# A change to a kernel

A Trainium2 kernel in raw Bass. Each change is traced through the code before it is run; then its result is given, and at the end why.

## The inputs

From the reference program:

~~~python
D_MODEL = 1024
BATCH = 1
SEQ = 128
DEPTH = 2
DEC_BATCH = 1
DEC_SEQ = 512
PAST_LEN = 128
GRID_W = 64
HEAD_DIM = 64
ATTN_WIDTH = D_MODEL // 2
ATTN_HEADS = ATTN_WIDTH // HEAD_DIM
ATTN_KV_HEADS = ATTN_HEADS // 4
ATTN_GROUP = ATTN_HEADS // ATTN_KV_HEADS
KV_WIDTH = ATTN_KV_HEADS * HEAD_DIM
HG_WIDTH = D_MODEL // 4
HG_DK = 64
HG_DV = 64
HG_HEADS = HG_WIDTH // HG_DK
FT_WIDTH = D_MODEL // 4
FT_CH = 64
FT_GROUPS = FT_WIDTH // FT_CH
MIX_WIDTH = ATTN_WIDTH + HG_WIDTH + FT_WIDTH
IN_WIDTH = ATTN_WIDTH + 2 * KV_WIDTH + 5 * HG_WIDTH + FT_WIDTH
IN_SPLITS = (
    ATTN_WIDTH,
    ATTN_WIDTH + KV_WIDTH,
    ATTN_WIDTH + 2 * KV_WIDTH,
    ATTN_WIDTH + 2 * KV_WIDTH + HG_WIDTH,
    ATTN_WIDTH + 2 * KV_WIDTH + 2 * HG_WIDTH,
    ATTN_WIDTH + 2 * KV_WIDTH + 3 * HG_WIDTH,
    ATTN_WIDTH + 2 * KV_WIDTH + 4 * HG_WIDTH,
    ATTN_WIDTH + 2 * KV_WIDTH + 5 * HG_WIDTH,
)
N_GROUPS = 4
EXPERTS_PER_GROUP = 4
N_EXPERTS = N_GROUPS * EXPERTS_PER_GROUP
~~~

The reference program's inputs, by name, type and shape:

~~~text
x_prompt: float32 [1, 128, 1024]
x_sample: float32 [1, 512, 1024]
cache_k: float32 [1, 2, 128, 2, 64]
cache_v: float32 [1, 2, 128, 2, 64]
state_fwd: float32 [1, 2, 4, 64, 64]
state_bwd: float32 [1, 2, 4, 64, 64]
c: float32 [1, 1024]
c_ctx: float32 [1024]
w_ada: float32 [2, 1024, 6144]
b_ada: float32 [2, 6144]
norm1_w: float32 [2, 1024]
norm2_w: float32 [2, 1024]
w_in: float32 [2, 1024, 2304]
q_norm_w: float32 [2, 64]
k_norm_w: float32 [2, 64]
hg_lb: float32 [2, 2, 256]
hg_norm_w: float32 [2, 64]
w_ft: float32 [2, 4, 64, 64]
w_out: float32 [2, 1024, 1024]
w_gr: float32 [2, 1024, 4]
b_gr: float32 [2, 4]
w_er: float32 [2, 1024, 16]
b_er: float32 [2, 16]
w_gate: float32 [2, 16, 1024, 256]
w_up: float32 [2, 16, 1024, 256]
w_down: float32 [2, 16, 256, 1024]
~~~

## The kernel

This version passes the check below. Parts that the changes do not touch are left out, as marked.

~~~python
from contextlib import ExitStack
import concourse.bass as bass
from concourse import mybir
ALU = mybir.AluOpType
ACT = mybir.ActivationFunctionType
AX_X = mybir.AxisListType.X
F32 = mybir.dt.float32
F32R = mybir.dt.float32r
I32 = mybir.dt.int32
U8 = mybir.dt.uint8
P = 128
D = 1024
KC = D // P
DEPTH = 2
NP, NS = 128, 512
TOK = NP + NS
TT = TOK // P
GROUPS = ((0, 0, NP), (1, NP, TOK))
HD = 64
CH = 64
NCH = TOK // CH
PROMPT_CH = NP // CH
HALVES = (32, 16, 8, 4, 2, 1)
NE, TOPK = 16, 2
NEG, EPG = 4, 4
DE = 256
MT = (TOPK * TOK + NE * (P - 1)) // P
SLOTS = MT * P
EPS = 1e-6
IN_W = 2304
BIG = 3.0e38
C_Q, C_K, C_HQ, C_HF, C_HG, C_FT = 0, 4, 5, 7, 11, 13
MIX = (0, 1, 2, 3, 11, 12, 13, 14)
RING = 5
ADA_HALF, IN_ITEMS, OUT_ITEMS = 12, 9, 4
IN_ORDER = (4, 5, 3, 7, 2, 0, 1, 8, 6)
def expert_items(l):
    s = []
    for i in range(MT + 1):
        s += [("gate", l, i), ("up", l, i)] if i < MT else []
        s += [("down", l, i - 1)] if i >= 1 else []
    return s
def weight_stream():
    s = []
    for l in range(DEPTH):
# ... lines 46 to 52 left out
        if l + 1 < DEPTH:
            s += [("ada", l + 1, ADA_HALF + i) for i in range(ADA_HALF)]
    return s
STREAM = weight_stream()
ITEM = {item: n for n, item in enumerate(STREAM)}
WB = 4
XB = 4
REST_BY = {("gate", 0): "dve", ("gate", 1): "pool", ("up", 0): "dve", ("up", 1): "dve", ("down", 0): "pool", ("down", 1): "dve"}
UNITS = [(k, l, j, h) for l in range(DEPTH) for k, _, j in expert_items(l) for h in range(2)]
UNIT = {u: n for n, u in enumerate(UNITS)}
REST_COUNT = {}
for _n, _u in enumerate(UNITS):
    REST_COUNT[_u] = 1 + sum(REST_BY[v[0], v[3]] == REST_BY[_u[0], _u[3]] for v in UNITS[:_n])
ADA_AT = (5, 7, 9, 10, 11, ADA_HALF)
PA_COND, PA_N1, PA_N2, PA_QN, PA_KN, PA_HN, PA_LB, PA_ROWS = 0, 16, 32, 48, 50, 52, 54, 62
PB0 = 64
NU = 8 * TT
N_PARAM_DMAS = 12
CONSTS = ("ident", "blockones", "ones", "rot", "tri", "dft64", "cosT", "sinT",
          "dft_s", "dft_p", "lvl", "restart", "tileno")
def shape_constants():
    import numpy as np
    c = {}
    c["ident"] = np.eye(P, dtype=np.float32)
    bo = np.zeros((P, P), np.float32)
    bo[:64, :64] = 1
    bo[64:, 64:] = 1
    c["blockones"] = bo
    c["ones"] = np.ones((P, P), np.float32)
    rot = np.zeros((P, P), np.float32)
    for m in range(P):
        if m % 32 < 16:
            rot[m + 16, m] = -1.0
        else:
            rot[m - 16, m] = 1.0
    c["rot"] = rot
    c["tri"] = np.triu(np.ones((P, P), np.float32), 1)
    k = np.arange(64)
    th = 2 * np.pi * ((k[:, None] * k[None, :]) % 64) / 64
    d64 = np.zeros((P, 2, P), np.float32)
    for b in range(2):
        d64[64 * b:64 * b + 64, 0, 64 * b:64 * b + 64] = np.cos(th)
        d64[64 * b:64 * b + 64, 1, 64 * b:64 * b + 64] = -np.sin(th)
    c["dft64"] = d64
    half = 32
    inv = (1.0 / (np.float32(10000.0) ** (np.arange(0, half, 2, dtype=np.float32) / np.float32(half)))).astype(np.float32)
    t = np.arange(NS)
    row, col = (t // 64).astype(np.float32), (t % 64).astype(np.float32)
    cosT, sinT = np.zeros((P, NS), np.float32), np.zeros((P, NS), np.float32)
    for p in range(P):
        d = p % 64
        ang = ((row if d < 32 else col) * inv[d % 16]).astype(np.float32)
        cosT[p], sinT[p] = np.cos(ang), np.sin(ang)
    c["cosT"], c["sinT"] = cosT, sinT
    def dft(n):
        i = np.arange(n)
        a = 2 * np.pi * ((i[:, None] * i[None, :]) % n) / n
        s = 1.0 / np.sqrt(n * 64.0)
        both = np.stack([np.cos(a) * s, np.sin(a) * s], 0)
        return both.reshape(2, n // P, P, n).transpose(2, 0, 1, 3).astype(np.float32).copy()
    c["dft_s"], c["dft_p"] = dft(NS), dft(NP)
    lvl = np.zeros((P, 2, len(HALVES), P), np.float32)
    s, q = np.arange(P)[:, None], np.arange(P)[None, :]
    for i, m in enumerate(HALVES):
        same = (s // (2 * m)) == (q // (2 * m))
        lvl[:, 0, i] = same & (s % (2 * m) < m) & (q % (2 * m) >= m)
        lvl[:, 1, i] = same & (s % (2 * m) >= m) & (q % (2 * m) < m)
    c["lvl"] = lvl
    c["restart"] = np.broadcast_to((np.arange(TOK) % CH != 0).astype(np.float32), (P, TOK)).copy()
    tn = np.zeros((P, 64), np.float32)
    tn[:, 0:MT] = np.arange(MT)
    tn[:, 32:36] = np.arange(4)
    tn[:, 40:40 + TT] = np.arange(TT)[None] * P + np.arange(P)[:, None]
    c["tileno"] = tn
    return c
def chunk_order(d):
    way = 1 if d == 0 else -1
    return list(range(PROMPT_CH))[::way] + list(range(PROMPT_CH, NCH))[::way]
def nth(l, n, i, ways=2):
    return l * ((n + ways - 1 - i % ways) // ways) + i // ways + 1
def all_of(eng, sems, l, n, each):
    for i in range(2):
        eng.wait_ge(sems[i], each * nth(l, n, n - 1 if (n - 1) % 2 == i else n - 2))
def _proj_unit(u):
    i, j = IN_ORDER[u // 2], u % 2
    def pair(ps):
        return ps[:, 1024 * (u % 2):1024 * (u % 2) + 1024]
    if (i, j) == (2, 1):
        return lambda pT, v, t, ps: (v[:, :, :], pair(ps)[:, 0:TOK].rearrange("p (t e) -> p t e", t=TT))
    if (i, j) == (6, 0):
        return lambda pT, v, t, ps: (t[:, 0:4, :], pair(ps).rearrange("p (t e) -> p t e", t=4))
    if (i, j) == (6, 1):
        return lambda pT, v, t, ps: (t[:, 4, :], pair(ps)[:, 0:256])
    c = 2 * i + j - (0 if i < 3 else 1 if i < 6 else 3)
    return lambda pT, v, t, ps: (pT[:, c, :], pair(ps)[:, 0:TOK])
PROJ_EVAC = [_proj_unit(u) for u in range(18)]
AFTER = {1: ("gate", 0), 2: ("gate", 1), 3: ("gate", 2), 4: ("gate", 3), 6: ("silu", 0), 7: ("silu", 1),
         8: ("silu", 2), 9: ("silu", 3), 10: ("qk", 0), 12: ("qk", 1), 13: ("qk", 2), 14: ("qk", 3), 15: ("qk", 4),
         16: ("qk", 5)}
QK_CHUNKS = (4, 0, 1, 2, 3)
GATE_CHUNKS = (5, 6, 11, 12)
PBUF = (4, 5, 8)
def build_program(nc, A, C, outs):
    y_prompt, y_sample, o_ck, o_cv, o_sf, o_sb = outs
    ctx = ExitStack()
    with ctx:
        def sb(name, shape, dt=F32):
            return ctx.enter_context(nc.sbuf_tensor(name, shape, dt))
        def sem(name):
            return ctx.enter_context(nc.semaphore(name))
        K = {n: sb("c_" + n, list(C[n].shape), U8 if n == "lvl" else F32) for n in CONSTS}
        ident, blockones, ones, rot, tri = (K[n] for n in ("ident", "blockones", "ones", "rot", "tri"))
# ... lines 165 to 167 left out
        hT_flat = hT[:, :, :].rearrange("p k t -> p (k t)")
# ... lines 169 to 172 left out
        i_tok = sb("i_tok", [P, TT, 256])
# ... lines 174 to 192 left out
        scr_at = nc.sbuf_base
        scr = sb("scr", [P, 12, TOK])
        scr_flat = scr[:, :, :].rearrange("p k t -> p (k t)")
        st = sb("st", [P, 3, 8])
        kout = scr[:, 11, 0:P]
        lgt = scr[0:NEG + NE, 5, :]
        rt = scr_flat[:, 6144:6844]
        slot_i = sb("slot_i", [P, TT, TOPK], I32)
        slot_tok = sb("slot_tok", [P, MT], I32)
        tile_e = sb("tile_e", [P, 32], I32)
        wgt = sb("wgt", [P, TT, TOPK])
        S = hT_flat[:, 0:9 * P].rearrange("p (n v) -> p n v", v=P)
        aT = hT_flat[:, 1280:2560].rearrange("p (n v) -> p n v", v=P)
        kz = hT_flat[:, 2560:2560 + 4 * TOK].rearrange("p (b h t) -> p b h t", b=2, h=2)
        lvl_f = pT_flat[:, 0:2 * len(HALVES) * P].rearrange("p (d i t) -> p d i t", d=2, t=P)
        rows = pT_flat[:, 2048:2304].rearrange("p (a b) -> p a b", a=2)
        ck_row = pT_flat[:, 2304:2304 + DEPTH * P].rearrange("p (l t) -> p l t", l=DEPTH)
        slot_row = i_tok[:, :, :].rearrange("p t e -> p (t e)").rearrange("p (i s) -> p i s", s=P)
        slot_tile = v_tok[:, :, :].rearrange("p t e -> p (t e)")[:, 0:TT * TOPK * MT].rearrange("p (i j) -> p i j", j=MT)
        xg = pT_flat[:, 0:XB * D].rearrange("p (b d) -> p b d", b=XB)
        sg = pT_flat[:, 4096:4608].rearrange("p (b f) -> p b f", b=2)
        hid = pT_flat[:, 4608:5120].rearrange("p (b f) -> p b f", b=2)
        yb = pT_flat[:, 5632:7680].rearrange("p (b d) -> p b d", b=2)
# ... lines 216 to 218 left out
        ps = ctx.enter_context(nc.psum_tensor("ps", [P, 8 * 512], F32))
# ... lines 220 to 223 left out
        def bank(b, n=512, off=0):
            return ps[:, b * 512 + off:b * 512 + off + n]
        h_dram = nc.dram_tensor("h_rows", (TOK, D), F32).ap()
        y_dram = nc.dram_tensor("y_rows", (SLOTS, D), F32).ap()
# ... lines 228 to 236 left out
        nsq = sem("nsq"); nsum = sem("nsum"); nrs = sem("nrs"); nscaled = sem("nscaled"); h_ok = sem("h_ok")
        proj_ps = sem("proj_ps"); proj_act = sem("proj_act"); proj_dve = sem("proj_dve")
        qsq = sem("qsq"); qsum = sem("qsum"); qrs = sem("qrs"); qnorm = sem("qnorm")
        qrot = sem("qrot"); qcos = sem("qcos"); qk_ok = sem("qk_ok")
        ck_ps = sem("ck_ps"); ck_sb = sem("ck_sb"); cache_out = sem("cache_out"); ko_sb = sem("ko_sb"); rt_e = sem("rt_e")
        sc_ps = sem("sc_ps"); sc_max = sem("sc_max"); sc_exp = sem("sc_exp"); sc_norm = sem("sc_norm")
        pt_ps = sem("pt_ps"); pt_sb = sem("pt_sb"); av_ps = sem("av_ps"); av_sb = sem("av_sb")
        sl_e = sem("sl_e"); sl_ok = sem("sl_ok")
        gt_in = sem("gt_in"); gt_e = sem("gt_e"); gt_den = sem("gt_den"); gt_ln = sem("gt_ln"); gt_ok = sem("gt_ok")
        dk_d = sem("dk_d"); dk_e = sem("dk_e"); dk_ok = sem("dk_ok")
        lv_d = sem("lv_d"); lv_e = sem("lv_e"); lv_ok = sem("lv_ok")
        g_ps = sem("g_ps"); kz_zero = sem("kz_zero"); dg_in = sem("dg_in"); g_used = sem("g_used"); s_ok = sem("s_ok")
        inter_ps = sem("inter_ps"); intra_ps = sem("intra_ps")
        on_sq = sem("on_sq"); on_sum = sem("on_sum"); on_rs = sem("on_rs"); on_ok = sem("on_ok")
        state_out = sem("state_out")
        f_ab = sem("f_ab"); f_abs = sem("f_abs"); f_z = sem("f_z"); f_zs = sem("f_zs"); f_o = sem("f_o"); f_os = sem("f_os")
        op_ps = sem("op_ps"); x_mid = sem("x_mid")
        lgt_ps = sem("lgt_ps"); lgt_sb = sem("lgt_sb"); lg_ps = sem("lg_ps"); lg_sb = sem("lg_sb"); rt_m = sem("rt_m"); rk_ps = sem("rk_ps"); rt_ok = sem("rt_ok")
        hr_ps = sem("hr_ps"); hr_sb = sem("hr_sb"); hr_out = [sem(f"hr_out{i}") for i in range(2)]
        tb_in = sem("tb_in"); tb_ps = sem("tb_ps"); tb_ok = sem("tb_ok")
        xg_in = [sem(f"xg_in{i}") for i in range(XB)]; xg_ps = sem("xg_ps"); xg_sb = sem("xg_sb")
# ... lines 258 to 263 left out
        N_CONST = len(CONSTS) - 1
        def item_dmas(n):
            kind, l, i = STREAM[n]
            return 4 if kind == "in" and IN_ORDER[i] < 2 else 3 if kind == "out" else 1
# ... lines 268 to 271 left out
        def free_slot(eng, n):
            kind, l, i = STREAM[n]
            if kind == "ada":
                eng.wait_ge(ada_ps, l * 2 * ADA_HALF + i + 1)
            elif kind == "in":
                eng.wait_ge(proj_ps, 2 * (l * IN_ITEMS + i + 1))
            elif kind == "out":
                eng.wait_ge(op_ps, 2 * (l * OUT_ITEMS + i + 1))
            else:
                for h in range(2):
                    eng.wait_ge(w_lo[REST_BY[kind, h]], REST_COUNT[kind, l, i, h])
        def multiplied(eng, kind, l, i):
            eng.wait_ge(w_used, UNIT[kind, l, i, 1] + 1)
        def unit_parts(kind, l, i, h):
            return slot(ITEM[kind, l, i])[:, 1024 * h:1024 * h + 1024], w_split[UNIT[kind, l, i, h] % WB]
        def rest(eng, engine, name, kind, l, i, h):
            src, dst = unit_parts(kind, l, i, h)
            eng.wait_ge(w_hi, UNIT[kind, l, i, h] + 1)
            engine.tensor_tensor(dst[:, 1, :], src, dst[:, 0, :], ALU.subtract).then_inc(w_lo[name], 1)
        def slot(n):
            return ring[:, n % RING, :]
        def x_whole(eng, l):
            if l == 0:
                eng.wait_ge(xt_act, 3)
                eng.wait_ge(xt_dve, 2)
            else:
                eng.wait_ge(x_new, KC * TT * l)
        block = ctx.enter_context(nc.Block())
        @block.sync
        def _(sp):
# ... lines 302 to 306 left out
            def next_item(n):
                if n >= RING:
                    free_slot(sp, n - RING)
                return slot(n), slot_in[n % RING]
            experts = [None, None]
            for n, (kind, l, i) in enumerate(STREAM):
# ... lines 313 to 316 left out
                elif kind == "in":
                    w_in = A["w_in"][l].rearrange("(k p) n -> p k n", p=P)
                    c0 = IN_ORDER[i]
                    if c0 < 2:
                        view = dst.rearrange("p (k c b j) -> p k c b j", k=KC, c=2, b=2)
                        for b in range(2):
                            for c in range(2):
                                at = 256 * b + 128 * c0 + 64 * c
                                sp.dma_start(view[:, :, c, b, :], w_in[:, :, at:at + 64]).then_inc(s, 16)
                    else:
                        sp.dma_start(cols, w_in[:, :, 256 * c0:256 * c0 + 256]).then_inc(s, 16)
# ... lines 328 to 349 left out
        def _(pool):
            steps = [0]
            def seq(ins):
                steps[0] += 1
                ins.then_inc(pool_step, 1)
                pool.wait_ge(pool_step, steps[0])
            nc.gpsimd.memset(wft[:], 0.0).then_inc(zero_done, 1)
            nc.gpsimd.memset(s_init[:], 0.0).then_inc(zero_done, 1)
            nc.gpsimd.memset(eps_t[:], EPS).then_inc(zero_done, 1)
            pool.wait_ge(zero_done, 3)
            for l in range(DEPTH):
# ... lines 361 to 368 left out
                pool.dma_start(br[0:1, l, NEG:], A["b_er"][l:l + 1]).then_inc(late_in, 16)
            pool.wait_ge(consts_in, 16 * N_CONST)
            for l in range(DEPTH):
                for i, c in enumerate(QK_CHUNKS):
                    n = l * 5 + i
                    pool.wait_ge(qnorm, n + 1)
                    if n >= 2:
                        pool.wait_ge(qk_ok, n - 1)
                    nc.gpsimd.tensor_tensor(scr[:, 2 + i % 2, 0:NS], pT[:, c, NP:], K["cosT"][:], ALU.mult).then_inc(qcos, 1)
                pool.wait_ge(proj_ps, 18 * (l + 1))
                nc.gpsimd.memset(hT_flat[:, 2560:], 0.0).then_inc(kz_zero, 1)
                for p in range(2):
                    for d in range(2):
                        u = (l * 2 + p) * 2 + d
                        if p == 0 and d == 0:
                            pool.wait_ge(gt_ok, 4 * l + 4)
                            pool.wait_ge(qk_ok, 5 * (l + 1))
                        b = pT[:, C_HF + 2 * d + p, :]
                        for i, m in enumerate(HALVES):
                            if i == 2:
                                if u % 4 == 0:
                                    pool.wait_ge(pt_ps, NU * (l + 1))
                                    pool.wait_ge(sl_ok, 4 * (l + 1))
                                if u >= 1:
                                    pool.wait_ge(g_ps, 9 * (u - 1) + 3)
                                nc.gpsimd.tensor_tensor(scr[:, 4, :], pT[:, C_HQ + p, :], decayed[:, 2 * d + p, :],
                                                        ALU.mult).then_inc(dg_in, 1)
                            n = u * 6 + i
                            if n >= 2:
                                pool.wait_ge(lv_ok, 3 * (n - 1))
                            bv = b.rearrange("p (n m) -> p n m", m=2 * m)
                            dv = scr[:, 2 + i % 2, :].rearrange("p (n m) -> p n m", m=2 * m)
                            nb = TOK // (2 * m)
                            if d == 0:
                                ref = bv[:, :, m - 1:m].to_broadcast([P, nb, m])
                                q, k = slice(m, 2 * m), slice(0, m)
                            else:
                                ref = bv[:, :, m:m + 1].to_broadcast([P, nb, m])
                                q, k = slice(0, m), slice(m, 2 * m)
                            nc.gpsimd.tensor_tensor(dv[:, :, q], bv[:, :, q], ref, ALU.subtract).then_inc(lv_d, 1)
                            nc.gpsimd.tensor_tensor(dv[:, :, k], ref, bv[:, :, k], ALU.subtract).then_inc(lv_d, 1)
                pool.wait_ge(tb_ok, l + 1)
                all_of(pool, hr_out, l, TT, 16)
                def gather(j):
                    if j >= XB:
                        pool.wait_ge(xg_ps, l * MT + j - XB + 1)
                    pool.indirect_dma_start(xg[:, j % XB, :], None, h_dram,
                                            bass.IndirectOffsetOnAxis(ap=slot_tok[:, j:j + 1], axis=0)).then_inc(xg_in[j % XB], 16)
# ... lines 417 to 441 left out
        def _(act):
            steps = [0]
            def seq(ins):
                steps[0] += 1
                ins.then_inc(act_step, 1)
                act.wait_ge(act_step, steps[0])
            def A_(out, in_, f, **kw):
                return nc.scalar.activation(out, in_, f, **kw)
            r0 = rows[:, 0, :]
            n_par = 0
            for src, at, cnt in (("c_ctx", PA_COND, 8), ("c", PA_COND + 8, 8)):
                v = A[src] if src == "c_ctx" else A[src][0]
                act.dma_start(r0[at:at + cnt, :], v.rearrange("(k p) -> k p", p=P)).then_inc(params_in, 16)
                n_par += 1
            for src, at in (("norm1_w", PA_N1), ("norm2_w", PA_N2)):
                act.dma_start(r0[at:at + 16, :], A[src].rearrange("l (k p) -> (l k) p", p=P)).then_inc(params_in, 16)
                n_par += 1
            for src, at in (("q_norm_w", PA_QN), ("k_norm_w", PA_KN), ("hg_norm_w", PA_HN)):
                for b in range(2):
                    act.dma_start(r0[at:at + 2, 64 * b:64 * b + 64], A[src]).then_inc(params_in, 16)
                    n_par += 1
            act.dma_start(r0[PA_LB:PA_LB + 8, :], A["hg_lb"].rearrange("l d (k p) -> (l d k) p", p=P)).then_inc(params_in, 16)
# ... lines 464 to 498 left out
            def ada(l, half, first=0, end=ADA_HALF):
                for i in range(first, end):
                    n = (2 * l + half) * ADA_HALF + i
                    act.wait_ge(ada_ps, n + 1)
                    if n >= 2:
                        act.wait_ge(ada_tr, n - 1)
                    A_(mrow[:, i % 2, :], bank(4 + i % 2, 256)[0:2, :], ACT.Copy).then_inc(ada_sb, 1)
            def evacuated(l, u):
                act.wait_ge(proj_act if u % 2 == 0 else proj_dve, 9 * l + u // 2 + 1)
            def gate(l, i):
                n = 4 * l + i
                act.wait_ge(gt_in, 2 * (n + 1))
                for j in range(2):
                    A_(scr[:, 2 + j, :], scr[:, 4 + j, :], ACT.Exp).then_inc(gt_e, 1)
                act.wait_ge(gt_den, n + 1)
                A_(scr[:, 6, :], scr[:, 7, :], ACT.Ln).then_inc(gt_ln, 1)
                if l > 0:
                    A_(scr[:, 8, :], scr[:, 9, :], ACT.Ln).then_inc(gt_ln, 1)
            def silu(l, i):
                n = 4 * l + i
                if n >= 2:
                    act.wait_ge(sl_ok, n - 1)
                evacuated(l, 4 + i)
                A_(scr[:, i % 2, :], pT[:, GATE_CHUNKS[i], :], ACT.Exp, scale=-1.0).then_inc(sl_e, 1)
# ... lines 523 to 537 left out
            for l in range(DEPTH):
# ... lines 539 to 542 left out
                for u in range(18):
                    if u % 2 == 0:
                        act.wait_ge(proj_ps, 18 * l + u + 1)
                        dst, src = PROJ_EVAC[u](pT, v_tok, i_tok, ps)
                        A_(dst, src, ACT.Copy).then_inc(proj_act, 1)
# ... lines 548 to 575 left out
                for p in range(2):
                    for d in range(2):
                        u = (l * 2 + p) * 2 + d
                        act.wait_ge(gt_ok, 4 * l + 4)
                        if u >= 1:
                            act.wait_ge(dk_ok, 2 * u)
                            act.wait_ge(s_ok, 8 * u)
                        A_(scr[:, 8, :], pT[:, C_HF + 2 * d + p, :], ACT.Exp).then_inc(dk_e, 1)
                        act.wait_ge(dk_d, u + 1)
                        A_(scr[:, 10, :], scr[:, 10, :], ACT.Exp).then_inc(dk_e, 1)
                        for i in range(6):
                            n = u * 6 + i
                            act.wait_ge(lv_d, 2 * (n + 1))
                            A_(scr[:, 2 + i % 2, :], scr[:, 2 + i % 2, :], ACT.Exp).then_inc(lv_e, 1)
                        act.wait_ge(s_ok, 8 * (u + 1))
                        for h in range(2):
                            hs = slice(64 * h, 64 * h + 64)
                            act.dma_start((o_sf, o_sb)[d][0, l, 2 * p + h], S[hs, 1, hs]).then_inc(state_out, 16)
                    n = 2 * l + p
                    act.wait_ge(intra_ps, 2 * n + 2)
                    r = scr[:, 0, :]
                    A_(r, ps[:, 3072:3072 + TOK], ACT.Square).then_inc(on_sq, 1)
                    act.wait_ge(on_sum, n + 1)
                    seq(A_(r, ps[:, 0:TOK], ACT.Ln, scale=1.0 / HD, bias=eps_t[:, 0:1]))
# ... lines 600 to 606 left out
                act.wait_ge(lgt_ps, l + 1)
                A_(lgt, ps[0:NEG + NE, 0:TOK], ACT.Copy).then_inc(lgt_sb, 1)
                for t in range(TT):
                    n = l * TT + t
# ... lines 611 to 623 left out
                def rounded(kind, i, h):
                    u = UNIT[kind, l, i, h]
                    src, dst = unit_parts(kind, l, i, h)
                    if h == 0:
                        act.wait_ge(slot_in[ITEM[kind, l, i] % RING], landed[ITEM[kind, l, i]])
                    if u >= WB:
                        act.wait_ge(w_used, u - WB + 1)
                    A_(dst[:, 0, :], src, ACT.Copy).then_inc(w_hi, 1)
# ... lines 632 to 666 left out
                def weigh(t):
                    act.wait_ge(y_in[t % 2], 32 * nth(l, TT, t))
                    A_(y1[:, t % 2, :], y1[:, t % 2, :], ACT.Copy, scale=wgt[:, t, 0:1]).then_inc(y_w, 1)
                def output(t):
                    act.wait_ge(fin_ps, t + 1)
                    A_(xrow[:, t, :], ps[:, 2048 + 1024 * (t % 2):2048 + 1024 * (t % 2) + D], ACT.Copy).then_inc(fin_sb, 1)
                    act.wait_ge(fin_sb, t + 1)
                    dst = y_prompt[0] if t == 0 else y_sample[0, (t - 1) * P:t * P, :]
                    act.dma_start(dst, xrow[:, t, :]).then_inc(fin_out, 16)
# ... lines 676 to 690 left out
        def _(dve):
            steps = [0]
            V = nc.vector
            def seq(ins):
                steps[0] += 1
                ins.then_inc(dve_step, 1)
                dve.wait_ge(dve_step, steps[0])
# ... lines 698 to 723 left out
            def norm(l, which):
                n0 = (l * 2 + which) * KC
                dve.wait_ge(nrs, 2 * l + which + 1)
                rs = scr[:, 2, :]
                for k in range(KC):
                    for g, a, b in GROUPS:
                        r = rs[:, NS:] if g == 0 else rs[:, 0:NS]
                        V.scalar_tensor_tensor(hT[:, k, a:b], xT[:, k, a:b], amul[:, l, which, k, g:g + 1], r,
                                               ALU.mult, ALU.mult).then_inc(nscaled, 1)
            def modulations(l, half):
                dve.wait_ge(ada_tr, (2 * l + half + 1) * ADA_HALF)
                at = PB0 + 48 * l + 24 * half
                bias = par[:, at:at + 24].unsqueeze(2).to_broadcast([P, 24, 2])
                seq(V.tensor_tensor(mods[:, l, 3 * half:3 * half + 3].rearrange("p s k g -> p (s k) g"),
                                    bank(7, 48).rearrange("p (n g) -> p n g", g=2), bias, ALU.add))
                at = (PA_N1, PA_N2)[half] + 8 * l
                w = par[:, at:at + 8].unsqueeze(2).to_broadcast([P, KC, 2])
                V.scalar_tensor_tensor(amul[:, l, half], mods[:, l, 3 * half + 1], 1.0, w, ALU.add, ALU.mult).then_inc(mods_ok, 1)
                dve.wait_ge(mods_ok, 2 * l + half + 1)
            def evacuated(l, u):
                dve.wait_ge(proj_act if u % 2 == 0 else proj_dve, 9 * l + u // 2 + 1)
            def silu(l, i):
                c, n, e = GATE_CHUNKS[i], 4 * l + i, scr[:, i % 2, :]
                dve.wait_ge(sl_e, n + 1)
                seq(V.tensor_scalar(e, e, 1.0, None, ALU.add))
                seq(V.reciprocal(e, e))
                V.tensor_tensor(pT[:, c, :], pT[:, c, :], e, ALU.mult).then_inc(sl_ok, 1)
# ... lines 751 to 792 left out
            for l in range(DEPTH):
# ... lines 794 to 797 left out
                for u in range(18):
                    if u % 2 == 1:
                        dve.wait_ge(proj_ps, 18 * l + u + 1)
                        dst, src = PROJ_EVAC[u](pT, v_tok, i_tok, ps)
                        V.tensor_copy(dst, src).then_inc(proj_dve, 1)
# ... lines 803 to 827 left out
                                      bank(6 + (i - 3) % 2, P)[64 * b:64 * b + 64, :]).then_inc(av_sb, 1)
                def decay_keys(p, d):
                    u = (l * 2 + p) * 2 + d
                    end = CH - 1 if d == 0 else 0
                    bv = pT[:, C_HF + 2 * d + p, :].rearrange("p (n m) -> p n m", m=CH)
                    if u >= 1:
                        dve.wait_ge(g_ps, 9 * (u - 1) + 1)
                    V.tensor_tensor(scr[:, 10, :].rearrange("p (n m) -> p n m", m=CH),
                                    bv[:, :, end:end + 1].to_broadcast([P, NCH, CH]), bv, ALU.subtract).then_inc(dk_d, 1)
                dve.wait_ge(kz_zero, l + 1)
                decay_keys(0, 0)
                for p in range(2):
                    for d in range(2):
                        u = (l * 2 + p) * 2 + d
                        q, k = pT[:, C_HQ + p, :], decayed[:, 2 * d + p, :]
                        eb, qd, kd = scr[:, 8, :], scr[:, 9, :], scr[:, 10, :]
                        end = CH - 1 if d == 0 else 0
                        dve.wait_ge(dk_e, 2 * (u + 1))
                        V.tensor_tensor(kd, kd, k, ALU.mult).then_inc(dk_ok, 1)
# ... lines 847 to 849 left out
                        def level(i):
                            m = HALVES[i]
                            n = u * 6 + i
                            dve.wait_ge(lv_e, n + 1)
                            if n >= 2:
                                dve.wait_ge(g_ps, (n - 2) // 6 * 9 + (n - 2) % 6 + 4)
                            def halves(x, which):
                                return x.rearrange("p (n m) -> p n m", m=2 * m)[:, :, which]
                            qs, ks = (slice(m, 2 * m), slice(0, m)) if d == 0 else (slice(0, m), slice(m, 2 * m))
                            e = scr[:, 2 + i % 2, :]
                            V.tensor_tensor(halves(scr[:, 6 + i % 2, :], qs), halves(q, qs), halves(e, qs), ALU.mult).then_inc(lv_ok, 1)
                            for h in range(2):
                                hs = slice(64 * h, 64 * h + 64)
                                V.tensor_tensor(halves(kz[hs, i % 2, h, :], ks), halves(k[hs, :], ks), halves(e[hs, :], ks),
                                                ALU.mult).then_inc(lv_ok, 1)
                        g0 = u * 9
                        level(0)
                        level(1)
                        dve.wait_ge(g_ps, g0 + 1)
                        if p == 0 and d == 0:
                            dve.wait_ge(cache_out, 16 * 2 * (l + 1))
                        V.tensor_copy(scr[:, 11, :], ps[:, 1536 * ((g0) % 2):1536 * ((g0) % 2) + TOK]).then_inc(g_used, 1)
                        dve.wait_ge(g_ps, g0 + 2)
                        o = 1536 * ((g0 + 1) % 2)
                        if u >= 1:
                            dve.wait_ge(state_out, 32 * u)
                        for i, cnt in ((1, 4), (0, 5)):
                            ins = V.tensor_tensor(S[:, i::2, :], ps[:, o + 1024 * i:o + 1024 * i + cnt * P].rearrange("p (n v) -> p n v", v=P),
                                                  blockones[:].unsqueeze(1).to_broadcast([P, cnt, P]), ALU.mult)
                            if i == 1:
                                seq(ins)
                        ins.then_inc(g_used, 1)
                        dve.wait_ge(g_used, g0 + 2)
                        order = chunk_order(d)
                        def state(j):
                            ch = order[j]
                            prev = s_init[:, l, d, p, :] if j == PROMPT_CH else S[:, j - 1, :]
                            if 8 * u + j > 1:
                                dve.wait_ge(s_ok, 8 * u + j - 1)
                            V.scalar_tensor_tensor(S[:, j, :], prev, eb[:, ch * CH + end:ch * CH + end + 1], S[:, j, :],
                                                   ALU.mult, ALU.add).then_inc(s_ok, 1)
                        for i in range(7):
                            g = g0 + 2 + i
                            o = 1536 * (g % 2)
                            dve.wait_ge(g_ps, g + 1)
                            if i == 0:
                                if u >= 1:
                                    dve.wait_ge(intra_ps, u)
                                V.tensor_tensor(aT, ident[:].unsqueeze(1).to_broadcast([P, 10, P]),
                                                ps[:, o:o + 10].unsqueeze(2).to_broadcast([P, 10, P]), ALU.mult).then_inc(g_used, 1)
                            else:
                                m, n = HALVES[i - 1], CH // HALVES[i - 1]
                                qs = slice(m, 2 * m) if d == 0 else slice(0, m)
                                def queries(x):
                                    return x.rearrange("p a (n m) -> p a n m", m=2 * m)[:, :, :, qs]
                                mask = queries(K["lvl"][:, d, i - 1:i, :]).to_broadcast([P, 2 * TT, n, m])
                                dve.wait_ge(g_used, g)
                                V.copy_predicated(queries(aT), mask,
                                                  queries(ps[:, o:o + 1280].rearrange("p (a t) -> p a t", t=P))).then_inc(g_used, 1)
                            if 1 <= i <= 4:
                                level(i + 1)
# ... lines 911 to 936 left out
                R = lambda at, n: rt[:, at:at + n]
# ... lines 938 to 948 left out
                def first_max(vals, mx, onehot):
                    seq(V.tensor_reduce(mx, vals, AX_X, ALU.max))
                    seq(V.tensor_tensor(t4, vals, mx.to_broadcast([P, TT, 4]), ALU.is_lt))
                    seq(V.scalar_tensor_tensor(t4, t4, 8.0, iota4, ALU.mult, ALU.add))
                    seq(V.tensor_reduce(s5, t4, AX_X, ALU.min))
                    seq(V.tensor_tensor(onehot, iota4, s5.to_broadcast([P, TT, 4]), ALU.is_equal))
# ... lines 955 to 1086 left out
        def _(pe):
            mm = nc.tensor.matmul
            def item(n):
                pe.wait_ge(slot_in[n % RING], landed[n])
                return slot(n)
            def columns(out, lhs, rhs, parts, start, stop, **kw):
                for a, b in parts:
                    ins = mm(out[:, a:b], lhs, rhs[:, a:b], start=start, stop=stop, **kw)
                return ins
            WIDE = ((0, 512), (512, TOK))
# ... lines 1097 to 1112 left out
            def norm(l, which):
                n0 = (l * 2 + which) * KC
                for k in range(KC):
                    pe.wait_ge(nsq, n0 + k + 1)
                    sq = scr[:, k % 2, :]
                    mm(bank(5), ones[:], sq[:, NP:], start=(k == 0), stop=(k == KC - 1))
                    mm(bank(6, NP), ones[:], sq[:, 0:NP], start=(k == 0), stop=(k == KC - 1)).then_inc(nsum, 1)
            def ada(l, half, first, end):
                for i in range(first, end + (end == ADA_HALF)):
# ... lines 1122 to 1135 left out
            def output(t):
                pe.wait_ge(x_new, KC * (TT * (DEPTH - 1) + t + 1))
                if t >= 2:
                    pe.wait_ge(fin_sb, t - 1)
                if t == 0:
                    pe.wait_ge(dn_sb, MT * DEPTH)
                for k in range(KC):
                    last = nc.tensor.transpose(ps[:, 2048 + 1024 * (t % 2) + k * P:2048 + 1024 * (t % 2) + (k + 1) * P],
                                               xT[:, k, t * P:(t + 1) * P], ident[:])
                last.then_inc(fin_ps, 1)
# ... lines 1146 to 1148 left out
            for l in range(DEPTH):
# ... lines 1150 to 1154 left out
                def unit(u):
                    if u >= 2:
                        pe.wait_ge(proj_act if u % 2 == 0 else proj_dve, 9 * l + (u - 2) // 2 + 1)
                    return ps[:, 1024 * (u % 2):1024 * (u % 2) + 1024]
                def qk(i):
                    if i < 5:
                        n = l * 5 + i
                        pe.wait_ge(qsq, n + 1)
                        if i >= 1:
                            pe.wait_ge(qrs, n)
                        columns(ps[:, 3072:4096], blockones[:], scr[:, i % 2, :], WIDE, True, True).then_inc(qsum, 1)
                    if i >= 1:
                        n, c = l * 5 + i - 1, QK_CHUNKS[i - 1]
                        pe.wait_ge(qnorm, n + 1)
                        if i >= 3:
                            pe.wait_ge(qk_ok, n - 1)
                        mm(bank(4 + (i - 1) % 2), rot[:], pT[:, c, NP:], start=True, stop=True).then_inc(qrot, 1)
                for i, c0 in enumerate(IN_ORDER):
                    w = item(ITEM["in", l, i]).rearrange("p (k n) -> p k n", k=KC)
                    for j in range(2):
# ... lines 1175 to 1181 left out
                        else:
# ... lines 1183 to 1186 left out
                            for s, t in enumerate(tiles):
                                for k in range(KC):
                                    last = mm(out[:, s * width:(s + 1) * width], hT[:, k, t * P:(t + 1) * P],
                                              w[:, k, a:a + width], start=(k == 0), stop=(k == KC - 1))
                        last.then_inc(proj_ps, 1)
                        if u in AFTER and AFTER[u][0] == "qk":
                            qk(AFTER[u][1])
# ... lines 1194 to 1237 left out
                for p in range(2):
                    for d in range(2):
# ... lines 1240 to 1243 left out
                        def buffer(g):
                            if g >= 2:
                                pe.wait_ge(g_used, g - 1)
                            return ps[:, 1536 * (g % 2):1536 * (g % 2) + 1536]
                        if d == 0 and u > 0:
# ... lines 1249 to 1251 left out
                        for t in range(TT):
                            last = nc.tensor.transpose(out[:, t * P:(t + 1) * P], scr[:, 10, t * P:(t + 1) * P], ident[:])
                        last.then_inc(g_ps, 1)
                        out = buffer(g0 + 1)
                        pe.wait_ge(g_used, g0 + 1)
                        order = chunk_order(d)
                        for i in range(9):
                            t, h = order[i] // 2, slice(64 * (order[i] % 2), 64 * (order[i] % 2) + 64)
                            at = 1024 * (i % 2) + (i // 2) * P
                            last = mm(out[:, at:at + P], scr[h, 11, t * P:(t + 1) * P],
                                      i_tok[h, t, p * P:(p + 1) * P], start=True, stop=True)
                        last.then_inc(g_ps, 1)
                        for i in range(7):
                            g = g0 + 2 + i
                            out = buffer(g)
                            if i == 0:
                                pe.wait_ge(dg_in, u + 1)
                                for t in range(TT):
                                    last = mm(out[:, t:t + 6:5], scr[:, 4, t * P:(t + 1) * P], blockones[:, 0:P:64], start=True, stop=True)
                            else:
                                pe.wait_ge(lv_ok, 3 * (u * 6 + i))
                                for h in range(2):
                                    for t in range(TT):
                                        last = mm(out[:, (h * TT + t) * P:(h * TT + t + 1) * P], kz[:, (i - 1) % 2, h, t * P:(t + 1) * P],
                                                  scr[:, 6 + (i - 1) % 2, t * P:(t + 1) * P], start=True, stop=True)
                            last.then_inc(g_ps, 1)
                            if i == 5:
                                pe.wait_ge(s_ok, 8 * (u + 1))
                                pe.wait_ge(dk_ok, 2 * u + 2)
                                for j, ch in enumerate(order):
                                    if j == 0:
                                        continue
                                    state = (S[:, 0, :] if j == 1 else s_init[:, l, d, p, :] if j == PROMPT_CH
                                             else S[:, j - 1, :])
                                    last = mm(ps[:, 3072 + ch * CH:3072 + (ch + 1) * CH], state,
                                              scr[:, 9, ch * CH:(ch + 1) * CH], start=(d == 0 and ch in (1, 8)),
                                              stop=False, skip_group_check=True)
                                last.then_inc(inter_ps, 1)
                        pe.wait_ge(g_used, g0 + 9)
                        for h in range(2):
                            for t in range(TT):
                                last = mm(ps[64 * h:64 * h + 64, 3072 + t * P:3072 + (t + 1) * P],
                                          i_tok[:, t, p * P + 64 * h:p * P + 64 * h + 64], aT[:, h * TT + t, :],
                                          start=False, stop=(d == 1), skip_group_check=True)
                        last.then_inc(intra_ps, 1)
                    n = 2 * l + p
                    pe.wait_ge(on_sq, n + 1)
                    pe.wait_ge(g_used, (u + 1) * 9)
                    columns(ps[:, 0:1024], blockones[:], scr[:, 0, :], WIDE, True, True).then_inc(on_sum, 1)
                pe.wait_ge(on_ok, 2 * (l + 1))
                for p in range(2):
                    for s in range(2):
                        last = mm(bank(6, P, (2 * p + s) * P), K["dft64"][:, s, :], wft[:, l, p, :], start=True, stop=True)
                last.then_inc(f_ab, 1)
                pe.wait_ge(f_abs, l + 1)
                for p in range(2):
                    for t in range(TT):
                        last = mm(ps[:, 1536 * p + 256 * t:1536 * p + 256 * t + 256], pT[:, C_FT + p, t * P:(t + 1) * P],
                                  scr_flat[:, 256 * p:256 * p + 256], start=True, stop=True)
                    last.then_inc(f_z, 1)
# ... lines 1312 to 1376 left out
                def products(out, x, w, start, stop):
                    mm(out, x[0], w[0], start=start, stop=False)
                    mm(out, x[0], w[1], start=False, stop=False)
                    return mm(out, x[1], w[0], start=False, stop=stop)
                def unit_split(kind, i, h):
                    pe.wait_ge(w_lo[REST_BY[kind, h]], REST_COUNT[kind, l, i, h])
                    return w_split[UNIT[kind, l, i, h] % WB]
# ... lines 1384 to 1441 left out
_INS = ["x_prompt", "x_sample", "cache_k", "cache_v", "state_fwd", "state_bwd", "c", "c_ctx", "w_ada", "b_ada",
        "norm1_w", "norm2_w", "w_in", "q_norm_w", "k_norm_w", "hg_lb", "hg_norm_w", "w_ft", "w_out",
        "w_gr", "b_gr", "w_er", "b_er", "w_gate", "w_up", "w_down"]
_OUTS = [(1, NP, D), (1, NS, D), (1, DEPTH, NP, 2, HD), (1, DEPTH, NP, 2, HD), (1, DEPTH, 4, HD, HD), (1, DEPTH, 4, HD, HD)]
def kernel(**inputs):
# ... lines 1447 to 1452 left out
    for name in _INS:
        a = _np.ascontiguousarray(inputs[name])
        arrays[f"in_{name}_dram"] = a
        A[name] = nc.dram_tensor(f"in_{name}_dram", a.shape, _mybir.dt.from_np(a.dtype), kind="ExternalInput").ap()
    for name, a in shape_constants().items():
        arrays[f"const_{name}_dram"] = a
        C[name] = nc.dram_tensor(f"const_{name}_dram", a.shape, _mybir.dt.from_np(a.dtype), kind="ExternalInput").ap()
    outs = [nc.dram_tensor(f"out_{i}_dram", s, _mybir.dt.float32, kind="ExternalOutput").ap() for i, s in enumerate(_OUTS)]
# ... lines 1461 to 1464 left out
~~~

## The check

Each version is built for the chip and then run in the instruction-level simulator with its race detector on. The run must end, and the outputs must be finite and agree with the reference within bounds. A version can fail by a data race, a semaphore race, a deadlock, NaN or inf, wrong values, a read of memory that it has not written, or a refusal by the build. The simulator fills memory that was never written with NaN and refuses most reads of bytes that still belong to an earlier tile.

## Change 1, to the kernel above

~~~diff
--- before.py
+++ after.py
@@ -68,6 +68,7 @@
 PB0 = 64
 NU = 8 * TT
 N_PARAM_DMAS = 12
+HEAD_TILE = {(h, t): 4 * h + t if t < 4 else 8 + h for h in range(2) for t in range(TT)}
 CONSTS = ("ident", "blockones", "ones", "rot", "tri", "dft64", "cosT", "sinT",
           "dft_s", "dft_p", "lvl", "restart", "tileno")
 def shape_constants():
@@ -203,7 +204,7 @@
         wgt = sb("wgt", [P, TT, TOPK])
         S = hT_flat[:, 0:9 * P].rearrange("p (n v) -> p n v", v=P)
         aT = hT_flat[:, 1280:2560].rearrange("p (n v) -> p n v", v=P)
-        kz = hT_flat[:, 2560:2560 + 4 * TOK].rearrange("p (b h t) -> p b h t", b=2, h=2)
+        kk = hT_flat[:, 2560:2560 + 2 * TOK].rearrange("p (b t) -> p b t", b=2)
         lvl_f = pT_flat[:, 0:2 * len(HALVES) * P].rearrange("p (d i t) -> p d i t", d=2, t=P)
         rows = pT_flat[:, 2048:2304].rearrange("p (a b) -> p a b", a=2)
         ck_row = pT_flat[:, 2304:2304 + DEPTH * P].rearrange("p (l t) -> p l t", l=DEPTH)
@@ -245,7 +246,7 @@
         gt_in = sem("gt_in"); gt_e = sem("gt_e"); gt_den = sem("gt_den"); gt_ln = sem("gt_ln"); gt_ok = sem("gt_ok")
         dk_d = sem("dk_d"); dk_e = sem("dk_e"); dk_ok = sem("dk_ok")
         lv_d = sem("lv_d"); lv_e = sem("lv_e"); lv_ok = sem("lv_ok")
-        g_ps = sem("g_ps"); kz_zero = sem("kz_zero"); dg_in = sem("dg_in"); g_used = sem("g_used"); s_ok = sem("s_ok")
+        g_ps = sem("g_ps"); lone_ps = sem("lone_ps"); dg_in = sem("dg_in"); g_used = sem("g_used"); s_ok = sem("s_ok")
         inter_ps = sem("inter_ps"); intra_ps = sem("intra_ps")
         on_sq = sem("on_sq"); on_sum = sem("on_sum"); on_rs = sem("on_rs"); on_ok = sem("on_ok")
         state_out = sem("state_out")
@@ -375,8 +376,6 @@
                     if n >= 2:
                         pool.wait_ge(qk_ok, n - 1)
                     nc.gpsimd.tensor_tensor(scr[:, 2 + i % 2, 0:NS], pT[:, c, NP:], K["cosT"][:], ALU.mult).then_inc(qcos, 1)
-                pool.wait_ge(proj_ps, 18 * (l + 1))
-                nc.gpsimd.memset(hT_flat[:, 2560:], 0.0).then_inc(kz_zero, 1)
                 for p in range(2):
                     for d in range(2):
                         u = (l * 2 + p) * 2 + d
@@ -395,7 +394,7 @@
                                                         ALU.mult).then_inc(dg_in, 1)
                             n = u * 6 + i
                             if n >= 2:
-                                pool.wait_ge(lv_ok, 3 * (n - 1))
+                                pool.wait_ge(lv_ok, 2 * (n - 1))
                             bv = b.rearrange("p (n m) -> p n m", m=2 * m)
                             dv = scr[:, 2 + i % 2, :].rearrange("p (n m) -> p n m", m=2 * m)
                             nb = TOK // (2 * m)
@@ -834,7 +833,6 @@
                         dve.wait_ge(g_ps, 9 * (u - 1) + 1)
                     V.tensor_tensor(scr[:, 10, :].rearrange("p (n m) -> p n m", m=CH),
                                     bv[:, :, end:end + 1].to_broadcast([P, NCH, CH]), bv, ALU.subtract).then_inc(dk_d, 1)
-                dve.wait_ge(kz_zero, l + 1)
                 decay_keys(0, 0)
                 for p in range(2):
                     for d in range(2):
@@ -858,10 +856,7 @@
                             qs, ks = (slice(m, 2 * m), slice(0, m)) if d == 0 else (slice(0, m), slice(m, 2 * m))
                             e = scr[:, 2 + i % 2, :]
                             V.tensor_tensor(halves(scr[:, 6 + i % 2, :], qs), halves(q, qs), halves(e, qs), ALU.mult).then_inc(lv_ok, 1)
-                            for h in range(2):
-                                hs = slice(64 * h, 64 * h + 64)
-                                V.tensor_tensor(halves(kz[hs, i % 2, h, :], ks), halves(k[hs, :], ks), halves(e[hs, :], ks),
-                                                ALU.mult).then_inc(lv_ok, 1)
+                            V.tensor_tensor(halves(kk[:, i % 2, :], ks), halves(k, ks), halves(e, ks), ALU.mult).then_inc(lv_ok, 1)
                         g0 = u * 9
                         level(0)
                         level(1)
@@ -1267,13 +1262,20 @@
                             if i == 0:
                                 pe.wait_ge(dg_in, u + 1)
                                 for t in range(TT):
-                                    last = mm(out[:, t:t + 6:5], scr[:, 4, t * P:(t + 1) * P], blockones[:, 0:P:64], start=True, stop=True)
+                                    a0, a1 = HEAD_TILE[0, t], HEAD_TILE[1, t]
+                                    last = mm(out[:, a0:a1 + 1:a1 - a0], scr[:, 4, t * P:(t + 1) * P], blockones[:, 0:P:64], start=True, stop=True)
                             else:
-                                pe.wait_ge(lv_ok, 3 * (u * 6 + i))
-                                for h in range(2):
-                                    for t in range(TT):
-                                        last = mm(out[:, (h * TT + t) * P:(h * TT + t + 1) * P], kz[:, (i - 1) % 2, h, t * P:(t + 1) * P],
-                                                  scr[:, 6 + (i - 1) % 2, t * P:(t + 1) * P], start=True, stop=True)
+                                pe.wait_ge(lv_ok, 2 * (u * 6 + i))
+                                def scores(h, t):
+                                    hs, at = slice(64 * h, 64 * h + 64), HEAD_TILE[h, t] * P
+                                    return mm(out[:, at:at + P], kk[hs, (i - 1) % 2, t * P:(t + 1) * P],
+                                              scr[hs, 6 + (i - 1) % 2, t * P:(t + 1) * P], start=True, stop=True)
+                                scores(0, 4).then_inc(lone_ps, 1)
+                                for t in range(4):
+                                    scores(1, t)
+                                    scores(0, t)
+                                pe.wait_ge(lone_ps, u * 6 + i)
+                                last = scores(1, 4)
                             last.then_inc(g_ps, 1)
                             if i == 5:
                                 pe.wait_ge(s_ok, 8 * (u + 1))
@@ -1288,10 +1290,10 @@
                                               stop=False, skip_group_check=True)
                                 last.then_inc(inter_ps, 1)
                         pe.wait_ge(g_used, g0 + 9)
-                        for h in range(2):
-                            for t in range(TT):
+                        for t in range(TT):
+                            for h in range(2):
                                 last = mm(ps[64 * h:64 * h + 64, 3072 + t * P:3072 + (t + 1) * P],
-                                          i_tok[:, t, p * P + 64 * h:p * P + 64 * h + 64], aT[:, h * TT + t, :],
+                                          i_tok[:, t, p * P + 64 * h:p * P + 64 * h + 64], aT[:, HEAD_TILE[h, t], :],
                                           start=False, stop=(d == 1), skip_group_check=True)
                         last.then_inc(intra_ps, 1)
                     n = 2 * l + p
~~~

### Trace

1. The hunks, in order.
- `HEAD_TILE`: new map (h, t) to a slot of 128 columns in the PSUM buffer and in `aT`.
- `kz` (per head, `hT_flat` 2560..5120) becomes `kk` (both heads, 2560..3840).
- Semaphore `kz_zero` is removed, `lone_ps` is added.
- Pool: `wait_ge(proj_ps, 18 * (l + 1))` and the memset of `hT_flat[:, 2560:]` are removed.
- Pool: the `lv_ok` wait goes from `3 * (n - 1)` to `2 * (n - 1)`.
- DVE: `wait_ge(kz_zero, l + 1)` is removed.
- DVE `level`: one 128-partition write to `kk` replaces two 64-partition writes; `lv_ok` rises by 2 per level.
- PE: diagonal columns by `HEAD_TILE`; score matmuls with K = 64 on partitions 0..63 or 64..127; `lv_ok` wait `2 * (u * 6 + i)`; `lone_ps` increment and wait.
- PE: intra loop with t outermost, `aT[:, HEAD_TILE[h, t], :]`.

2. `HEAD_TILE` with TT = 5: head 0 gives 0, 1, 2, 3, 8; head 1 gives 4, 5, 6, 7, 9. This is a permutation of 0..9. The DVE ops on `aT` treat all ten slots alike (`ident` broadcast over 10, mask broadcast over `2 * TT`). Diagonal: t = 0 writes `out[:, 0:5:4]`, columns 0 and 4; t = 3 writes 3 and 7; t = 4 writes `8:10:1`, columns 8 and 9. The intra matmul reads the same map. Producer and consumers agree.

3. `lv_ok` counts. After level n (n = u * 6 + i, 0..47) the value is 2(n + 1). PE at loop index i needs level i − 1 of unit u, number u * 6 + i − 1, done at 2(u * 6 + i). For u = 0, i = 1 that is 2; for u = 3, i = 4 it is 44; for u = 7, i = 6 it is 96, the final total. Pool at n = 2 waits for 2, level 0 read out of `scr[:, 2]`; at n = 47 it waits for 92, level 45 done, same parity. All increments come from the Vector queue, which the Trainium skill's "PSUM — Partial Sum Buffer" calls strict FIFO. No count is short or unreachable.

4. `lone_ps`: one increment per i in 1..6. At u = 0, i = 1 the wait is 1 after the first increment; at u = 1, i = 1 it is 7 after 6 + 1; at u = 7, i = 6 it is 48. Each wait names the increment issued nine instructions earlier on the same engine, and no later increment can precede it.

5. PSUM banks across row tiles. `buffer(g)` starts at column 0 (banks 0..2) or 1536 (banks 3..5), both bank aligned. Slots 0..3 fill the first bank, 4..7 the second, 8 and 9 the third. Head 0 operands start at partition 0, head 1 at partition 64, so they are different row tiles; the same PSUM page quotes that different row tiles may not access one bank at the same time and that software must synchronize them. Can two meet? For t < 4 head 0 writes only the first bank and head 1 only the second. The third bank takes `scores(0, 4)` and `scores(1, 4)`, and `pe.wait_ge(lone_ps, u * 6 + i)` stands between them, on an increment attached to the matmul itself. Across uses of one buffer, `pe.wait_ge(g_used, g - 1)` follows a DVE read that waited on `g_ps`. That increment sits on the last matmul, and "TensorE: Matmul & The Clock Gate" states that matmuls end in program order. Slot 8 at g is therefore finished before slot 9 at g + 2. Neighbouring g use other banks, and the inter matmuls use columns 3072 and up. No conflict arises.

6. Operands. `kk[hs, …]` is [64, 128] and `scr[hs, 6 + …]` is [64, 128], both starting at 0 or both at 64, with the output at partition 0: a legal tile position. Every score matmul has `start=True, stop=True` into its own columns, so cleared bits cost no data. The DVE write has all three operands at partition 0.

7. Values. Before, the zeros in `kz` removed the other head from a 128-deep sum. Now the slice `hs` sums over 64 partitions of one head, the same product. `level` writes only the `ks` columns of `kk`, while the matmul reads all 128 columns. What lies in the others? Each lhsT column gives one output partition s. The mask `lvl[:, 0, i]` requires `s % (2 * m) < m`, the `ks` half for d = 0, and the mirror for d = 1, so `copy_predicated` drops the rows from unwritten columns. Are those bytes written and finite? `kk` covers `hT[:, 4:6, :]` (4 × 640 = 2560, 6 × 640 = 3840), and `norm` writes `hT[:, k, a:b]` for every k and both groups before the projection. `kk` is a view of that tensor, so the stale bytes are finite activations or an earlier level's products. Masked products stay finite.

8. The removed chain `proj_ps` → memset → `kz_zero` ordered DVE's `kz` writes after PE's reads of `hT`. Does another line carry it? DVE's evacuation loop runs `dve.wait_ge(proj_ps, 18 * l + u + 1)` for odd u; u = 17 gives 18(l + 1), the same value, and it precedes `level` in DVE's program. That closes the write-after-read on `hT[:, 4:6]`, and also on `S` and `aT`. PE's reads of stale columns follow the `norm` writes, which the projection matmuls already consumed.

9. What did Pool lose with its `proj_ps` wait? It next waits on `gt_ok` ≥ 4l + 4 and `qk_ok` ≥ 5(l + 1) before touching `pT` and `scr[:, 2:4]`, and on `sl_ok`, `pt_ps` before `scr[:, 4]`. These cover its operands directly. Did `kz_zero` order DVE after other Pool work? Pool's earlier writes are the `qcos` products; their consumers are left out, and `decay_keys` touches `scr[:, 10]` and `pT` only. Uses of `hT_flat` in the attention lines are left out; none printed lies above 2560 except `kk`.

10. Reuse of `kk[:, i % 2]`: level n waits `g_ps` ≥ (n − 2)//6 · 9 + (n − 2)%6 + 4. For n = 2 that is 4, reached by g = 3, loop index i = 1, the reader of level 0. For n = 47: 63 + 3 + 4 = 70, g = 69, i = 4, the reader of level 3 in that buffer. The increment remains on the last matmul of the group, `scores(1, 4)`.

11. Intra order. Heads write PSUM partitions 0..63 and 64..127, different quadrants, with K = 128 and `start=False` as before. Each region still gets one matmul per d, so interleaving changes no sum and no written-bit.

12. Weighing. Counts match at first, middle and last trips, and the removed waits are covered by DVE's own `proj_ps` wait. The riskiest new access is the pair `scores(0, 4)` and `scores(1, 4)` in the third bank, closed by `pe.wait_ge(lone_ps, u * 6 + i)`; next is the read of stale `kk` columns, closed by the `norm` writes and the mask. The version is expected to pass.

Verdict before the run: it passes the check (chance of passing: 84 in 100).

### Result

The version passed the check. It also gave the right result on a Trainium2 chip.

## Why change 1 passed

A near version failed with a data race:

~~~text
PsumBankConflict: PSUM bank conflict (core 0): PE WRITE(ps) and the earlier PE WRITE(ps) both use PSUM bank 4, partitions 0-31, and nothing orders them: the earlier instruction is PE instruction #1069 and engine PE is only synchronized with PE instructions through #1058. PSUM collision: two Tensor Engine matmuls from different row tiles (stationary operands at SBUF partitions 64 and 0, tiling mode 64x128) write the same PSUM bank quadrant (partitions 0-127 and 0-127) without ordering. The PE array runs different row tiles of one tiling mode concurrently; on trn2 this is NRT error 1004 (PSUM_COLLISION) at 4 or more fp32 columns per matmul and silently wrong sums at 1-2 columns.
[cut]
~~~

From that version to this one (the hunks that bear on the fault; one other is left out):

~~~diff
--- before.py
+++ after.py
@@ -69,4 +69,5 @@
 NU = 8 * TT
 N_PARAM_DMAS = 12
+HEAD_TILE = {(h, t): 4 * h + t if t < 4 else 8 + h for h in range(2) for t in range(TT)}
 CONSTS = ("ident", "blockones", "ones", "rot", "tri", "dft64", "cosT", "sinT",
           "dft_s", "dft_p", "lvl", "restart", "tileno")
@@ -246,5 +247,5 @@
         dk_d = sem("dk_d"); dk_e = sem("dk_e"); dk_ok = sem("dk_ok")
         lv_d = sem("lv_d"); lv_e = sem("lv_e"); lv_ok = sem("lv_ok")
-        g_ps = sem("g_ps"); dg_in = sem("dg_in"); g_used = sem("g_used"); s_ok = sem("s_ok")
+        g_ps = sem("g_ps"); lone_ps = sem("lone_ps"); dg_in = sem("dg_in"); g_used = sem("g_used"); s_ok = sem("s_ok")
         inter_ps = sem("inter_ps"); intra_ps = sem("intra_ps")
         on_sq = sem("on_sq"); on_sum = sem("on_sum"); on_rs = sem("on_rs"); on_ok = sem("on_ok")
@@ -1262,12 +1263,18 @@
                                 pe.wait_ge(dg_in, u + 1)
                                 for t in range(TT):
-                                    last = mm(out[:, t:t + 6:5], scr[:, 4, t * P:(t + 1) * P], blockones[:, 0:P:64], start=True, stop=True)
+                                    a0, a1 = HEAD_TILE[0, t], HEAD_TILE[1, t]
+                                    last = mm(out[:, a0:a1 + 1:a1 - a0], scr[:, 4, t * P:(t + 1) * P], blockones[:, 0:P:64], start=True, stop=True)
                             else:
                                 pe.wait_ge(lv_ok, 2 * (u * 6 + i))
-                                for t in range(TT):
-                                    for h in range(2):
-                                        hs = slice(64 * h, 64 * h + 64)
-                                        last = mm(out[:, (h * TT + t) * P:(h * TT + t + 1) * P], kk[hs, (i - 1) % 2, t * P:(t + 1) * P],
-                                                  scr[hs, 6 + (i - 1) % 2, t * P:(t + 1) * P], start=True, stop=True)
+                                def scores(h, t):
+                                    hs, at = slice(64 * h, 64 * h + 64), HEAD_TILE[h, t] * P
+                                    return mm(out[:, at:at + P], kk[hs, (i - 1) % 2, t * P:(t + 1) * P],
+                                              scr[hs, 6 + (i - 1) % 2, t * P:(t + 1) * P], start=True, stop=True)
+                                scores(0, 4).then_inc(lone_ps, 1)
+                                for t in range(4):
+                                    scores(1, t)
+                                    scores(0, t)
+                                pe.wait_ge(lone_ps, u * 6 + i)
+                                last = scores(1, 4)
                             last.then_inc(g_ps, 1)
                             if i == 5:
~~~

The break was easiest in the score matmuls. `kk[hs, …]` and `scr[hs, 6 + …]` start at partition 0 for head 0 and 64 for head 1, so the heads are different row tiles. The deciding rule is in the Trainium skill's "PSUM — Partial Sum Buffer", and the message repeats it: different row tiles of one tiling mode may not write one bank × quadrant without synchronization.

The near version used slot `h * TT + t`. The second bank holds slots 4..7: head 0's t = 4 and head 1's t = 0, 1, 2, with no wait among them. The first score group is g = 3, whose buffer starts at column 1536 (banks 3, 4, 5), so its second bank is the message's bank 4. The pair is likely `(0, 4)` at partition 0 and one of those head 1 matmuls at partition 64.

The passing version keeps the same operands. `HEAD_TILE` gives head 0 slots 0..3 and head 1 slots 4..7, a bank each. Only slots 8 and 9 share the third bank, and `pe.wait_ge(lone_ps, u * 6 + i)` holds `scores(1, 4)` until `scores(0, 4).then_inc(lone_ps, 1)` has completed. `HEAD_TILE` without that wait: not run.

The trace in hindsight. Step 5 decided it: one bank per head for t < 4, and the `lone_ps` wait for the shared third bank.

Step 9 is false in "Pool's earlier writes are the `qcos` products": Pool also memsets `wft`, `s_init` and `eps_t`, and DVE's `state` reads `s_init`. That read stays ordered by `pool.wait_ge(zero_done, 3)`, then `lv_d`, then `lv_e`.

Step 7 rested on the left-out shape of `hT`, step 9 on the left-out attention lines. The pass settles both doubts for this run: the stale `kk` columns were written bytes and did not reach the outputs, and removing `kz_zero` exposed no race.

To carry over. When a 128-deep matmul is split into 64-partition matmuls starting at SBUF partitions 0 and 64, map each output's columns to its PSUM bank. Any bank × quadrant written from both starts needs, between the two matmuls, a wait that implies the earlier one has completed, or an explicit drain.
